# A change to a kernel

A Trainium2 kernel in raw Bass. Each change is traced through the code before it is run; then its result is given, and at the end why.

## The inputs

From the reference program:

~~~python
D_MODEL = 1024
BATCH = 1
SEQ = 512
DEPTH = 1
CHUNK = 64
Q_BLOCK = 128
D_PLE = 256
EPS = 1e-6
RET_HEADS = 4
RET_DK = 128
RET_DV = 128
RET_QK_WIDTH = RET_HEADS * RET_DK
RET_WIDTH = RET_HEADS * RET_DV
DIFF_HEADS = 4
DIFF_DH = 64
DIFF_DV = 2 * DIFF_DH
DIFF_QK_WIDTH = DIFF_HEADS * 2 * DIFF_DH
DIFF_WIDTH = DIFF_HEADS * DIFF_DV
MIX_WIDTH = RET_WIDTH + DIFF_WIDTH
IN_SPLITS = (RET_QK_WIDTH, RET_QK_WIDTH, RET_WIDTH, RET_WIDTH, DIFF_QK_WIDTH, DIFF_QK_WIDTH, DIFF_WIDTH)
IN_COLS = sum(IN_SPLITS)
N_GROUPS = 4
EXPERTS_PER_GROUP = 4
N_EXPERTS = N_GROUPS * EXPERTS_PER_GROUP
TOP_K_INNER = 2
D_EXPERT = 512
kernel_name = "hybrid_retention_diffattn_hmoe_ple"
_drawn_inputs = setup_inputs
def setup_inputs(seed: int = 0) -> dict:
    key = jax.random.key(seed)
    ks = jax.random.split(key, 24)
    f32 = jnp.float32
    nrm = lambda k, shape, s: jax.random.normal(k, shape, f32) * s
    gain = lambda k, shape: 1.0 + 0.01 * jax.random.normal(k, shape, f32)
    return {
        "x": nrm(ks[0], (BATCH, SEQ, D_MODEL), 1.0),
        "p": nrm(ks[1], (DEPTH, BATCH, SEQ, D_PLE), 1.0),
        "norm_mix": gain(ks[2], (DEPTH, D_MODEL)),
        "w_in": nrm(ks[3], (DEPTH, D_MODEL, IN_COLS), D_MODEL ** -0.5),
        "lam_q1": nrm(ks[4], (DEPTH, DIFF_DH), 0.1),
        "lam_k1": nrm(ks[5], (DEPTH, DIFF_DH), 0.1),
        "lam_q2": nrm(ks[6], (DEPTH, DIFF_DH), 0.1),
        "lam_k2": nrm(ks[7], (DEPTH, DIFF_DH), 0.1),
        "diff_subln": gain(ks[8], (DEPTH, DIFF_DV)),
        "w_out": nrm(ks[9], (DEPTH, MIX_WIDTH, D_MODEL), MIX_WIDTH ** -0.5),
        "norm_ffn": gain(ks[10], (DEPTH, D_MODEL)),
        "w_router_group": nrm(ks[11], (DEPTH, D_MODEL, N_GROUPS), D_MODEL ** -0.5),
        "b_router_group": nrm(ks[12], (DEPTH, N_GROUPS), 0.01),
        "w_router_expert": nrm(ks[13], (DEPTH, D_MODEL, N_EXPERTS), D_MODEL ** -0.5),
        "b_router_expert": nrm(ks[14], (DEPTH, N_EXPERTS), 0.01),
        "w_gate": nrm(ks[15], (DEPTH, N_EXPERTS, D_MODEL, D_EXPERT), D_MODEL ** -0.5),
        "w_up": nrm(ks[16], (DEPTH, N_EXPERTS, D_MODEL, D_EXPERT), D_MODEL ** -0.5),
        "w_down": nrm(ks[17], (DEPTH, N_EXPERTS, D_EXPERT, D_MODEL), D_EXPERT ** -0.5),
        "norm_ple": gain(ks[18], (DEPTH, D_MODEL)),
        "w_ple_gate": nrm(ks[19], (DEPTH, D_MODEL, D_MODEL), D_MODEL ** -0.5),
        "w_ple_proj": nrm(ks[20], (DEPTH, D_PLE, D_MODEL), D_PLE ** -0.5),
        "norm_final": gain(ks[21], (D_MODEL,)),
    }
def setup_inputs(seed=0):
    import zlib
    import numpy as np
    out = dict(_drawn_inputs(seed))
    spreads = {}
    factors = {'norm_mix': 3.078,
     'lam_k1': 3.126,
     'lam_q2': 3.169,
     'diff_subln': 8.0,
     'norm_ffn': 5.287,
     'b_router_group': 7.957,
     'b_router_expert': 5.427,
     'norm_ple': 8.0,
     'norm_final': 5.483}
    for name, (base, spread) in spreads.items():
        noise = np.random.default_rng([zlib.crc32(name.encode()), seed]).standard_normal(out[name].shape)
        drawn = base * np.exp(spread * noise) if base else spread * noise
        out[name] = __import__('jax').numpy.asarray(drawn.astype(out[name].dtype))
    for name, factor in factors.items():
        out[name] = (out[name] * factor).astype(out[name].dtype)
    return out
~~~

## The kernel

This version passes the check below. Parts that the changes do not touch are left out, as marked.

~~~python
from contextlib import ExitStack
import numpy as np
import concourse.bass as bass
from concourse import mybir
F32 = mybir.dt.float32
F32R = mybir.dt.float32r
I32 = mybir.dt.int32
U32 = mybir.dt.uint32
ALU = mybir.AluOpType
ACT = mybir.ActivationFunctionType
X = mybir.AxisListType.X
P = 128
SEQ, D = 512, 1024
NT = SEQ // P
KD = D // P
# ... lines 16 to 20 left out
D_PLE = 256
N_GROUPS, PER_GROUP, N_EXPERTS, D_EXPERT = 4, 4, 16, 512
TOP_K = 2
NR = N_GROUPS + N_EXPERTS
# ... lines 25 to 39 stand in the diff
QKV = 512
PARTS = [3072, 2048, 2560, 0, 512, 1024, 1536]
DV, DQ, DKEY, RQ, RK, RV, RG = range(7)
IN_UNITS = 2 * len(PARTS)
OUT_UNITS = D // UC
UNITS = IN_UNITS + OUT_UNITS
NATURAL = (DV, RV, RG)
# ... lines 47 to 54 stand in the diff
def outs_before(u):
    return sum(unit_outs(v) for v in range(u))
# ... lines 57 to 110 left out
def over_blocks(engine, total, step, ahead=0, group=GROUP):
    with engine.Fori(0, (MAX_BLOCKS - 1) // group) as turn:
        def guarded(k):
            b = group * turn + (1 + k)
            with engine.If(b + ahead < total):
                step(b, k, turn)
                if k + 1 < group:
                    guarded(k + 1)
        guarded(0)
def shape_constants():
# ... lines 121 to 132 left out
    src = np.broadcast_to(QUADS * (P * i + tok - SEQ), (P, TOP_K, NT))
    dst = np.broadcast_to(2 * (SEQ * k + P * i + tok - N_PAIRS), (P, TOP_K, NT))
    small = np.concatenate([
        np.eye(P),
        (s < np.arange(P)[None, :]).astype(float),
# ... lines 138 to 144 stand in the diff
    ], 1).astype(np.float32)
    return decay.reshape(P, -1), bias.reshape(P, -1), small
def trunk(nc, x, p, norm_mix, w_in, lam_q1, lam_k1, lam_q2, lam_k2, diff_subln, w_out, norm_ffn,
          w_rg, b_rg, w_re, b_re, w_gate, w_up, w_down, norm_ple, w_ple_gate, w_ple_proj,
          norm_final, decay_tab, bias_tab, small_tab, out):
    ctx = ExitStack()
    with ctx:
        K = 1024
        base = -(-nc.sbuf_base // 32) * 32
        def at(name, kb, shape, dt=F32):
            return nc.alloc_sbuf_tensor_at(name, shape, dt, offset=base + int(kb * K))
# ... lines 156 to 158 left out
        h2 = at("h2", 0, [P, NT, D])
        hT_hi = at("hT_hi", 48, [P, KD, SEQ], F32R)
        hT_lo = at("hT_lo", 108, [P, KD, SEQ], F32R)
        dkT = at("dkT", 64, [P, HEADS, SEQ])
# ... lines 163 to 171 stand in the diff
        hid = at("hid", 71, [P, UC])
        hidT = at("hidT", 72, [P, D_EXPERT // P, BLK])
        y_blk = [at(f"y_blk{i}", kb, [P, D // 2]) for i, kb in enumerate((73, 76, 101.25))]
# ... lines 175 to 184 stand in the diff
        gffn = at("gffn", 99.25, [P, D])
        w_r = at("w_r", 103.25, [P, KD, NR])
        cur = [104.0]
        def tiny(name, shape, dt=F32):
            n = int(np.prod(shape[1:])) * 4
            t = at(name, cur[0], shape, dt)
            cur[0] += -(-n // 32) * 32 / K
            assert cur[0] <= 107.75
            return t
# ... lines 194 to 222 left out
        rstd4 = tiny("rstd4", [P, NT])
        w_top = [tiny(f"w_top{k}", [P, NT]) for k in range(2)]
        src_row = tiny("src_row", [P, GROUPS], I32)
        dst_row = tiny("dst_row", [P, TABLE], I32)
# ... lines 227 to 233 stand in the diff
        rv = at("rv", 148, [P, NT, QKV])
        rg = at("rg", 156, [P, NT, QKV])
        dest = {DQ: dqT, DKEY: dkT, DV: dv, RQ: rqT, RK: rkT, RV: rv, RG: rg}
        decay = at("decay", 164, [P, HEADS, SEQ])
# ... lines 238 to 244 left out
        probsT = [at(f"probsT{i}", 193 + 5 * i, [P, 1280]) for i in range(2)]
        sq_head = at("sq_head", 203.75, [P, NT, P])
# ... lines 247 to 256 stand in the diff
            t = at(name, r0[0], shape, dt)
            r0[0] += -(-int(np.prod(shape[1:])) * 4 // 32) * 32 / K
            assert r0[0] <= 80
# ... lines 260 to 270 stand in the diff
        cand = routing("cand", [P, NT * 5, 4])
        cmin = routing("cmin", [P, NT * 5])
        oh = [routing(f"oh{k}", [P, NT, n, 4]) for k, n in enumerate((5, 4))]
# ... lines 274 to 280 left out
        vd = routing("vd", [P, NT])
# ... lines 282 to 310 stand in the diff
        b_proj = [bank[0], bank[1], bank[7]]
        b_score = bank[2:6]
# ... lines 313 to 318 left out
        def sem(name):
            return ctx.enter_context(nc.semaphore(name))
# ... lines 321 to 325 left out
        s_tab = sem("tables_loaded")
# ... lines 327 to 337 stand in the diff
        s_out = sem("out_stored")
# ... lines 339 to 375 left out
        x1_add = sem("x1_added")
# ... lines 377 to 392 left out
        rows_ready = sem("slot_rows_ready")
        table_ready = sem("block_tables_ready")
        p_T = sem("p_transposed")
        pT_ready = sem("pT_ready")
        ple_done = sem("ple_product_ready")
        ple_ready = sem("ple_evacuated")
        xT_ready = sem("rowsT_ready")
        gu_half_done = sem("gate_up_first_half_done")
        gu_done = sem("gate_up_done")
        sg_ready = sem("silu_ready")
        hid_ready = sem("hidden_ready")
        hidT_ready = sem("hiddenT_ready")
        dn_done = sem("down_done")
        dn_bank_free = sem("down_bank_free")
        y_ready = sem("block_out_ready")
# ... lines 408 to 429 left out
        def _(sp):
            w_in_v = w_in.rearrange("(k p) n -> p k n", p=P)
            w_out_v = w_out.rearrange("(k p) n -> p k n", p=P)
            def load_unit(u):
# ... lines 434 to 436 left out
                if u < IN_UNITS:
                    c = PARTS[u // 2] + UC * (u % 2)
                    src = w_in_v[:, :, c:c + UC]
                else:
                    c = UC * (u - IN_UNITS)
                    src = w_out_v[:, :, c:c + UC]
# ... lines 443 to 446 left out
            sp.dma_start(gmix[:], norm_mix.rearrange("(o n) -> o n", o=1).to_broadcast([P, D])).then_inc(s_gmix, 16)
            for half in range(2):
                ks = slice(half * KD // 2, (half + 1) * KD // 2)
                sp.dma_start(w_raw[0][:, ks, :],
                             w_in_v[:, ks, PARTS[0]:PARTS[0] + UC]).then_inc(s_raw[0] if half else s_half, 16)
# ... lines 452 to 454 left out
            for n, v in enumerate((lam_q1, lam_k1, lam_q2, lam_k2)):
                sp.dma_start(lamv[:, n, :], v.rearrange("(o n) -> o n", o=1).to_broadcast([P, 64])).then_inc(s_lam, 16)
            sp.dma_start(subln_b[:], diff_subln.rearrange("(o n) -> o n", o=1).to_broadcast([P, P])).then_inc(s_late, 16)
# ... lines 458 to 461 left out
            sp.dma_start(gffn[:], norm_ffn.rearrange("(o n) -> o n", o=1).to_broadcast([P, D])).then_inc(s_late, 16)
            sp.dma_start(w_r[:, :, 0:N_GROUPS], w_rg.rearrange("(k p) n -> p k n", p=P)).then_inc(s_late, 16)
            sp.dma_start(w_r[:, :, N_GROUPS:NR], w_re.rearrange("(k p) n -> p k n", p=P)).then_inc(s_late, 16)
            sp.dma_start(b_r[:, 0:N_GROUPS], b_rg.rearrange("(o n) -> o n", o=1).to_broadcast([P, N_GROUPS])).then_inc(s_late, 16)
            sp.dma_start(b_r[:, N_GROUPS:NR], b_re.rearrange("(o n) -> o n", o=1).to_broadcast([P, N_EXPERTS])).then_inc(s_late, 16)
# ... lines 467 to 470 left out
            for u in range(4, UNITS):
# ... lines 472 to 527 stand in the diff
                    r = 2 * (SEQ * k + P * i)
                    sp.dma_start(yg[i][k][:], y_rows[r:r + 2 * P].rearrange("(p q) c -> p (q c)", q=2)).then_inc(s_gather[i], 16)
# ... lines 530 to 536 left out
        def _(pool):
            pool.memset(ones[:], 1.0).then_inc(memsets, 1)
            pool.memset(eps[:], EPS).then_inc(memsets, 1)
            pool.wait_ge(memsets, 2)
            pool.dma_start(y_rows[2 * N_PAIRS:2 * N_PAIRS + 2].rearrange("r (a c) -> (r a) c", c=P),
                           ones[0:2 * HALF // P, :]).then_inc(s_ystored, 16)
            pool.wait_ge(rows_ready, 1)
# ... lines 544 to 547 left out
            def gather(buf, table, first):
                pool.sem_inc(gathers_begun, 1)
                for g in range(2):
                    rows_of = bass.IndirectOffsetOnAxis(ap=table[:, first + g:first + g + 1].bitcast(U32), axis=0)
                    pool.indirect_dma_start(out=rows[buf][:, g, :], out_offset=None, in_=h2_rows,
                                            in_offset=rows_of).then_inc(s_rows[buf], 16)
            def gather_by_column(b, buf, now, n_columns):
                columns(src_now[now], src_row, b, 2)
# ... lines 556 to 562 stand in the diff
                pool.sem_inc(scatters_begun, 1)
                rows_of = bass.IndirectOffsetOnAxis(ap=dst_now[buf][:].bitcast(U32), axis=0)
                pool.indirect_dma_start(out=y_rows, out_offset=rows_of, in_=y_blk[buf][:],
# ... lines 566 to 568 left out
            pool.wait_ge(rows_ready, 2)
            total = pool.value_load(cum_i[0:1, N_EXPERTS - 1:N_EXPERTS], min_val=N_EXPERTS // 2, max_val=MAX_BLOCKS)
            pool.wait_ge(xT_ready, 1)
            gather_by_column(ROW_BUFS, 0, ROW_BUFS, 1)
            def step(b, k, turn):
                pool.wait_ge(xT_ready, b + 1)
                gather_by_column(b + ROW_BUFS, (1 + k) % ROW_BUFS, k % 3, 2 * b)
                scatter(b - 1, k % 2, 2 * b + 1)
# ... lines 577 to 579 left out
        def _(act):
            chain = [0]
            def link(ins):
                chain[0] += 1
                ins.then_inc(act_chain, 1)
                act.wait_ge(act_chain, chain[0])
# ... lines 586 to 604 left out
            def first_split_hi(half):
                ks = slice(half * KD // 2, (half + 1) * KD // 2)
# ... lines 607 to 622 left out
            def evacuate(u, j):
                part, half = u // 2, u % 2
# ... lines 625 to 683 left out
            def x1T_evac(m):
# ... lines 685 to 687 left out
                nc.scalar.activation(x1T[m % 2][:], b_score[m % 4][:, 0:UC].rearrange("p (k t) -> p k t", k=2), ACT.Copy).then_inc(x1T_ready, 1)
            for u in range(OUT_UNITS):
                for i in range(NT):
                    m = NT * u + i
                    act.wait_ge(x1_add, m + 1)
# ... lines 693 to 696 left out
                    if u == OUT_UNITS - 1:
                        act.wait_ge(sum2_ready, i + 1)
                        nc.scalar.activation(rms2[:, i:i + 1], sum2[:, i:i + 1], ACT.Sqrt, bias=eps[:],
                                             scale=1.0 / D).then_inc(rms2_ready, 1)
                    if m:
                        x1T_evac(m - 1)
# ... lines 703 to 715 stand in the diff
                act.wait_ge(gu_done, b + 1)
                nc.scalar.activation(silu_g[:], b_gu[:, 0:UC], ACT.Silu).then_inc(sg_ready, 1)
# ... lines 718 to 729 stand in the diff
            for n in range(2 * NT):
                act.wait_ge(pg_lo, 2 * (n // 2 + 2))
                act.wait_ge(ple_done, n + 1)
                nc.scalar.activation(ple[:, n // 2, (n % 2) * HALF:(n % 2 + 1) * HALF], b_ple[n][:],
                                     ACT.Copy).then_inc(ple_ready, 1)
            def stage6_a(i):
# ... lines 736 to 743 left out
                nc.scalar.activation(rms3[:, i:i + 1], ssq3[:, i:i + 1], ACT.Sqrt, bias=eps[:], scale=1.0 / D).then_inc(rms3_ready, 1)
# ... lines 745 to 763 left out
        def _(dve):
            chain = [0]
            V = nc.vector
            def link(ins):
                chain[0] += 1
                ins.then_inc(dve_chain, 1)
                dve.wait_ge(dve_chain, chain[0])
            def route():
# ... lines 772 to 784 left out
                V.memset(member[:, 0, :], 0.0)
# ... lines 786 to 791 stand in the diff
                link(V.tensor_tensor(lg[:], b_o[:, 0:NT * NR].rearrange("p (t c) -> p t c", t=NT), wide(rstd2[:], NR),
                                     ALU.mult))
                link(V.tensor_tensor(lg[:], lg[:], all_tiles(b_r[:]), ALU.add))
# ... lines 795 to 805 left out
                V.tensor_tensor(prefix[:, 1:], with_last[:, 2:], with_last[:, 0:NT], ALU.add).then_inc(member_ready, 1)
# ... lines 807 to 809 left out
                V.tensor_reduce(vd[:], vpick[:], X, ALU.add).then_inc(vd_ready, 1)
# ... lines 811 to 820 left out
                pairs = slot_f[:].rearrange("p k t -> p (k t)")
# ... lines 822 to 830 left out
                V.tensor_tensor(slot_oh[:], wide(in_blk[:], P), all_pairs(minus_slot), ALU.is_equal).then_inc(slot_oh_ready, 1)
# ... lines 832 to 837 left out
                V.tensor_scalar(src_row[:], b_rows[0], row_offset[:, 0:1], None, ALU.add).then_inc(rows_ready, 1)
                n_grp = 2 * MAX_BLOCKS
# ... lines 840 to 843 left out
                for c in range(QUADS):
                    quad = slice(c * GRP, (c + 1) * GRP)
                    last = V.tensor_scalar(dst_row[quad], of_group[quad, :, c % 2], row_offset[quad, 1:2], None, ALU.add)
# ... lines 847 to 861 stand in the diff
                dve.wait_ge(ve_ready, 1)
                link(V.tensor_scalar(vs[:], ve[:], 1.0, None, ALU.add))
# ... lines 864 to 872 left out
            def normed(i):
# ... lines 874 to 877 left out
                V.scalar_tensor_tensor(xn[i % 2][:], xr[:, i, :], rstd[:, i:i + 1], gmix[:], ALU.mult,
                                       ALU.mult).then_inc(xn_ready, 1)
# ... lines 880 to 887 left out
            def first_split_lo(half):
                ks = slice(half * KD // 2, (half + 1) * KD // 2)
# ... lines 890 to 967 left out
            def mix_split_lo(q):
                dve.wait_ge(mix_hi, q + 1)
                V.tensor_tensor(mix_of(1, q), b_score[q % 4][:], mix_of(0, q).bitcast(F32), ALU.subtract).then_inc(mix_lo, 1)
# ... lines 971 to 981 left out
            for u in range(OUT_UNITS):
                for i in range(NT):
# ... lines 984 to 986 left out
                    V.tensor_tensor(part, b_proj[(P1_OUTS + m) % PROJ_BANKS][:, 0:UC], part, ALU.add).then_inc(x1_add, 1)
                    if u == OUT_UNITS - 1:
                        dve.wait_ge(x1_sq, m + 1)
                        V.tensor_reduce(sum2[:, i:i + 1], ssq2[:, i, :], X, ALU.add).then_inc(sum2_ready, 1)
                        dve.wait_ge(rms2_ready, i + 1)
                        link(V.reciprocal(rstd2[:, i:i + 1], rms2[:, i:i + 1]))
                        V.scalar_tensor_tensor(h2[:, i, :], xr[:, i, :], rstd2[:, i:i + 1], gffn[:], ALU.mult,
                                               ALU.mult).then_inc(h2_ready, 1)
                if u < 2:
# ... lines 996 to 1009 stand in the diff
                        last = V.transpose(hidT[(2 * q + h) * GRP:(2 * q + h + 1) * GRP, :, g * GRP:(g + 1) * GRP],
                                           hid[c * GRP:(c + 1) * GRP, h * P:(h + 1) * P].rearrange("p (d m) -> p m d", m=4))
                last.then_inc(hidT_ready, 1)
            last_block = dve.value_load(cum_i[0:1, N_EXPERTS:], min_val=N_EXPERTS // 2 - 1, max_val=MAX_BLOCKS - 1)
            def evacuate_y(b, buf, fresh=False):
                dve.wait_ge(dn_done, b + 1)
                if not fresh:
                    dve.wait_ge(s_ystored, 16 * b)
                V.tensor_copy(y_blk[buf][:], b_dn[:]).then_inc(y_ready, 1)
            def rows_turned(b, buf, loads):
                dve.wait_ge(s_rows[buf], 32 * loads)
                if not isinstance(b, int) or b:
                    dve.wait_ge(gu_done, b)
# ... lines 1023 to 1028 stand in the diff
            for b in range(2):
                rows_turned(b + 2, b, 2)
# ... lines 1031 to 1033 left out
            def step(b, k, turn):
                rows_turned(b + 3, k % 2, (GROUP // 2) * turn + (k + 4) // 2 + 1)
                hidden(b + 2)
                evacuate_y(b + 1, k % 2)
                hidden_turned(b + 2)
# ... lines 1039 to 1048 left out
            def stage6_a(i):
                dve.wait_ge(s_gather[i], 16 * TOP_K)
                link(V.scalar_tensor_tensor(xr[:, i, :], yg[i][0][:], w_top[0][:, i:i + 1], xr[:, i, :], ALU.mult, ALU.add))
                V.scalar_tensor_tensor(xr[:, i, :], yg[i][1][:], w_top[1][:, i:i + 1], xr[:, i, :], ALU.mult,
                                       ALU.add).then_inc(x2_ready, 1)
# ... lines 1054 to 1062 left out
            def stage6_b(i):
                for q in range(2):
                    half = slice(q * HALF, (q + 1) * HALF)
                    dve.wait_ge(gate_ready, 2 * i + q + 1)
                    link(V.tensor_tensor(yg[i][0][:, half], yg[i][0][:, half], ple[:, i, half], ALU.mult))
                    V.tensor_tensor(xr[:, i, half], xr[:, i, half], yg[i][0][:, half], ALU.add).then_inc(x3_ready, 1)
                dve.wait_ge(x3_sq, 2 * i + 2)
                V.tensor_tensor(sum4[:, i:i + 1], ssq4[:, i, 0:1], ssq4[:, i, 1:2], ALU.add).then_inc(sum4_ready, 1)
                dve.wait_ge(rms4_ready, i + 1)
# ... lines 1072 to 1077 stand in the diff
                                           ALU.mult).then_inc(res_ready, 1)
            for buf in range(ROW_BUFS):
                dve.wait_ge(s_rows[buf], 32 * ((total + (2 * ROW_BUFS - 1 - buf)) // ROW_BUFS))
# ... lines 1081 to 1091 left out
        def _(pe):
            T = nc.tensor
# ... lines 1094 to 1249 left out
            for m in range(NT * OUT_UNITS):
# ... lines 1251 to 1257 left out
                else:
                    pe.wait_ge(x1_add, m - PROJ_BANKS + 1)
# ... lines 1260 to 1262 left out
                if m >= 2:
                    logits(m - 2)
# ... lines 1265 to 1278 stand in the diff
                    last = T.matmul(b_rows[w],
# ... lines 1280 to 1316 stand in the diff
                                            start=(k == 0), stop=(k == KD - 1))
# ... lines 1318 to 1355 stand in the diff
            def x2_transpose(i):
# ... lines 1357 to 1397 left out
~~~

## The check

Each version is built for the chip and then run in the instruction-level simulator with its race detector on. The run must end, and the outputs must be finite and agree with the reference within bounds. A version can fail by a data race, a semaphore race, a deadlock, NaN or inf, wrong values, a read of memory that it has not written, or a refusal by the build. The simulator fills memory that was never written with NaN and refuses most reads of bytes that still belong to an earlier tile. The race detector takes semaphore waits and drains, with what follows from them, as order. Queue order serves between TensorE's matmuls and transposes, except in the row-tile case below; on another engine it does not order a compute instruction's write after an earlier compute instruction's read, whatever the distance. It also counts as data races, when nothing orders them, two engines on one PSUM bank and 32-partition quadrant, reads included; two matmuls from different row tiles of one tiling mode into one bank and quadrant; and two Pool instructions in which different Q7 cores both read or both write the same 16 partitions, the cores being counted from each operand's start partition. A wait on an engine's compute instruction covers its earlier compute instructions. Most reads of SBUF or PSUM bytes last written under another tensor's name are refused, padding included.

## Change 1, to the kernel above

~~~diff
--- before.py
+++ after.py
@@ -25,15 +25,13 @@
 BLK = 64
 GRP = 32
 ROW_BUFS = 2
-LOADS_0 = 8
-LOADS_1 = 64
 GROUP = 6
 MAX_GROUPS = (TOP_K * SEQ - N_EXPERTS) // GRP + N_EXPERTS
 MAX_BLOCKS = GROUP * (-(-(MAX_GROUPS // 2) // GROUP)) + 1
 TABLE = MAX_BLOCKS + 3
 GROUPS = 2 * TABLE
 QUADS = P // GRP
-SMALL = 2 * P + 4 + 64 + GROUPS + 5 + P + 16 + 2
+SMALL = 2 * P + 4 + 64 + GROUPS + 8 + P + 16 + 2
 HALF = D // 2
 N_PAIRS = TOP_K * SEQ
 UC = 256
@@ -47,8 +45,13 @@
 MASKED = -1e30
 ROUND = 1.5 * 2.0 ** 23
 ROUND_GRP = ROUND * GRP
-RING = 3
+GU_AT = [107.75, 155.75, 16]
+DN_AT = [139.75, 187.75, 48, 0]
+N_GU, N_DN = len(GU_AT), len(DN_AT)
+CODE_DN, CODE_E = 8, 128
+NO_GU, NO_DN = 2 * N_GU, 2 * N_DN
 PROJ_BANKS = 3
+GATE_PIECES = 4
 WARM_UP = 24
 def unit_outs(u):
     return NT if u >= IN_UNITS or u // 2 in NATURAL else 2
@@ -138,7 +141,7 @@
         np.tile(np.arange(PER_GROUP), (P, 1)),
         np.tile(np.arange(2 * 32) * GRP, (P, 1)),
         np.tile(np.arange(GROUPS) * GRP + ROUND_GRP, (P, 1)),
-        np.tile(np.arange(RING, N_EXPERTS, RING), (P, 1)),
+        np.tile(np.concatenate([np.arange(N_GU, N_EXPERTS, N_GU), np.arange(N_DN, N_EXPERTS, N_DN)]), (P, 1)),
         np.tile(-(np.arange(P) % GRP), (P, 1)),
         np.stack([src, dst], 3).reshape(P, -1),
         np.concatenate([s // GRP + QUADS * SEQ, s // BLK + 2 * N_PAIRS], 1),
@@ -163,9 +166,10 @@
         dv = at("dv", 72, [P, NT, QKV])
         mix_r = [at(f"mix_r{i}", 48 + 8 * i, [P, HEADS, SEQ], F32R) for i in range(2)]
         mix_d = [at(f"mix_d{i}", 64 + 8 * i, [P, HEADS, SEQ], F32R) for i in range(2)]
-        pT = at("pT", 48, [P, D_PLE // P, SEQ])
-        ple_proj = at("ple_proj", 56, [P, D_PLE // P, D])
-        p_sb = at("p_sb", 16, [P, NT, D_PLE])
+        p_sb = at("p_sb", 60, [P, NT, D_PLE])
+        pT = at("pT", 203.75, [P, D_PLE // P, SEQ])
+        ple_proj = at("ple_proj", 139.75, [P, D_PLE // P, D])
+        gfin = at("gfin", 147.75, [P, D])
         rows = [at(f"rows{i}", 64 + 2 * i, [P, 2, D // QUADS]) for i in range(ROW_BUFS)]
         rowsT = at("rowsT", 68, [P, KD, BLK])
         silu_g = at("silu_g", 70, [P, UC])
@@ -175,10 +179,10 @@
         out_sb = at("out_sb", 76, [P, D])
         xr = at("xr", 80, [P, NT, D])
         small = at("small", 96, [P, SMALL])
-        widths = [P, P, PER_GROUP, 2 * 32, GROUPS, (N_EXPERTS - 1) // RING, P, 4 * NT, 2]
+        widths = [P, P, PER_GROUP, 2 * 32, GROUPS, 8, P, 4 * NT, 2]
         starts = [sum(widths[:n]) for n in range(len(widths))]
         assert sum(widths) == SMALL
-        (ident, tri, iota4, first_slots, grp_marks, iota_ring, minus_slot, pair_rows,
+        (ident, tri, iota4, first_slots, grp_marks, ring_marks, minus_slot, pair_rows,
          row_offset) = [small[:, a:a + w] for a, w in zip(starts, widths)]
         subln_b = at("subln_b", 98.25, [P, P])
         ones = at("ones", 98.75, [P, P])
@@ -227,7 +231,7 @@
         src_now = [tiny(f"src_now{i}", [P, 2], I32) for i in range(3)]
         dst_now = [tiny(f"dst_now{i}", [P, 1], I32) for i in range(3)]
         cum_i = tiny("cum_i", [1, N_EXPERTS + 1], I32)
-        blk_code = tiny("blk_code", [1, MAX_BLOCKS], I32)
+        step_code = tiny("step_code", [1, 3 + MAX_BLOCKS], I32)
         dqT = at("dqT", 124, [P, HEADS, SEQ])
         rqT = at("rqT", 132, [P, HEADS, SEQ])
         rkT = at("rkT", 140, [P, HEADS, SEQ])
@@ -247,10 +251,8 @@
         sq_x1 = at("sq_x1", 205.75, [P, UC])
         lamv = at("lamv", 205.75, [P, 4, 64])
         lam_junk = at("lam_junk", 206.75, [P, 2, 64])
-        gfin = at("gfin", 203.75, [P, D])
-        RING_AT = [107.75, 155.75, 0]
-        ring_gu = [at(f"ring_gu{i}", RING_AT[i], [P, 2, KD, D_EXPERT]) for i in range(RING)]
-        ring_dn = [at(f"ring_dn{i}", RING_AT[i] + 32, [P, D_EXPERT // P, D]) for i in range(RING)]
+        ring_gu = [at(f"ring_gu{i}", kb, [P, 2, KD, D_EXPERT]) for i, kb in enumerate(GU_AT)]
+        ring_dn = [at(f"ring_dn{i}", kb, [P, D_EXPERT // P, D]) for i, kb in enumerate(DN_AT)]
         x1T = [at(f"x1T{i}", 203.75 + i, [P, 2, P]) for i in range(2)]
         r0 = [76.0]
         def routing(name, shape, dt=F32):
@@ -260,11 +262,11 @@
             return t
         ple_gate_raw = at("ple_gate_raw", 155.75, [P, KD, D])
         ple = ple_gate_raw[:, 1:1 + NT, :]
-        ple_hi = [at(f"ple_hi{i}", 16 * i, [P, KD, D // 2], F32R) for i in range(2)]
-        ple_lo = [at("ple_lo0", 32, [P, KD, D // 2], F32R), at("ple_lo1", 187.75, [P, KD, D // 2], F32R)]
-        yg = [[at(f"yg{i}_{k}", 108 + 8 * i + 4 * k, [P, D]) for k in range(2)] for i in range(NT)]
-        x2T_hi = [at(f"x2T_hi{i}", 140 + 8 * i, [P, KD, P], F32R) for i in range(2)]
-        x2T_lo = [at(f"x2T_lo{i}", 144 + 8 * i, [P, KD, P], F32R) for i in range(2)]
+        ple_hi = [at(f"ple_hi{i}", 16 + 16 * i, [P, KD, D // 2], F32R) for i in range(2)]
+        ple_lo = [at(f"ple_lo{i}", kb, [P, KD, D // 2], F32R) for i, kb in enumerate((48, 187.75))]
+        yg = [[at(f"yg{i}_{k}", 107.75 + 8 * i + 4 * k, [P, D]) for k in range(2)] for i in range(NT)]
+        x2T_hi = [at(f"x2T_hi{i}", 8 * i, [P, KD, P], F32R) for i in range(2)]
+        x2T_lo = [at(f"x2T_lo{i}", 4 + 8 * i, [P, KD, P], F32R) for i in range(2)]
         lg = routing("lg", [P, NT, NR])
         best = [routing(f"best{k}", [P, NT, n]) for k, n in enumerate((5, 4))]
         eq = routing("eq", [P, NT * 5, 4])
@@ -282,29 +284,30 @@
         ve = routing("ve", [P, NT])
         vs = routing("vs", [P, NT])
         vr = routing("vr", [P, NT])
-        E = at("E", 42, [P, 2, NT, 4, 4])
-        member = at("member", 42.5, [P, 1 + NT, 16])
-        with_last = at("with_last", 42.875, [P, 2 + NT, 16])
-        prefix = at("prefix", 43.25, [P, 1 + NT, 16])
-        nb_r = at("nb_r", 43.625, [P, 16])
-        nb = at("nb", 43.75, [P, 1 + N_EXPERTS])
-        one17 = at("one17", 43.875, [P, 1 + N_EXPERTS])
-        cum = at("cum", 44, [P, 1 + N_EXPERTS])
-        slots = at("slots", 44.25, [P, NT, 16])
-        slot_e = at("slot_e", 44.5, [P, 2, NT, 16])
-        slot_f = at("slot_f", 45, [P, 2, NT])
-        blk_r = at("blk_r", 45.125, [P, 2 * NT])
-        in_blk = at("in_blk", 45.25, [P, 2 * NT])
+        E = at("E", 50, [P, 2, NT, 4, 4])
+        member = at("member", 50.5, [P, 1 + NT, 16])
+        with_last = at("with_last", 50.875, [P, 2 + NT, 16])
+        prefix = at("prefix", 51.25, [P, 1 + NT, 16])
+        nb_r = at("nb_r", 51.625, [P, 16])
+        nb = at("nb", 51.75, [P, 1 + N_EXPERTS])
+        one17 = at("one17", 51.875, [P, 1 + N_EXPERTS])
+        cum = at("cum", 52, [P, 1 + N_EXPERTS])
+        slots = at("slots", 52.25, [P, NT, 16])
+        slot_e = at("slot_e", 52.5, [P, 2, NT, 16])
+        slot_f = at("slot_f", 53, [P, 2, NT])
+        blk_r = at("blk_r", 53.125, [P, 2 * NT])
+        in_blk = at("in_blk", 53.25, [P, 2 * NT])
         blk_oh = at("blk_oh", 100.5, [P, 2 * NT, GROUPS])
         blk_rows = at("blk_rows", 68, [P, 2, 2 * NT, GROUPS])
         slot_oh = at("slot_oh", 203.75, [P, 2 * NT, P])
-        grp_ge = at("grp_ge", 40, [1, 2 * MAX_BLOCKS, 16])
-        grp_e = at("grp_e", 46, [1, 2 * MAX_BLOCKS])
-        grp_rge = at("grp_rge", 43.25, [1, 2 * MAX_BLOCKS, 5])
-        grp_q = at("grp_q", 46.25, [1, 2 * MAX_BLOCKS])
-        code = [at(f"code{i}", 46.5 + 0.125 * i, [1, MAX_BLOCKS]) for i in range(2)]
-        steps_f = at("steps_f", 45.75, [1, N_EXPERTS])
-        steps_r = at("steps_r", 45.875, [1, N_EXPERTS])
+        grp_ge = at("grp_ge", 48, [1, 2 * MAX_BLOCKS, 16])
+        grp_e = at("grp_e", 54, [1, 2 * MAX_BLOCKS])
+        grp_rge = at("grp_rge", 51.25, [1, MAX_BLOCKS, 8])
+        turns = [at(f"turns{i}", 54.25 + 0.125 * i, [1, MAX_BLOCKS]) for i in range(2)]
+        pair_sum = at("pair_sum", 54.5, [1, MAX_BLOCKS])
+        code = [at(f"code{i}", 54.625 + 0.125 * i, [1, MAX_BLOCKS]) for i in range(3)]
+        steps_f = at("steps_f", 53.75, [1, N_EXPERTS])
+        steps_r = at("steps_r", 53.875, [1, N_EXPERTS])
         h2_rows = nc.dram_tensor("h2_rows", [QUADS * (SEQ + 1), D // QUADS], F32, kind="Internal").ap()
         y_rows = nc.dram_tensor("y_rows", [2 * N_PAIRS + 2, HALF], F32, kind="Internal").ap()
         bank = [ctx.enter_context(nc.psum_tensor(f"bank{i}", [P, 512], F32)) for i in range(8)]
@@ -327,11 +330,14 @@
         s_lam = sem("lambda_vectors_loaded")
         s_raw = [sem(f"unit_loaded{i}") for i in range(2)]
         s_h2 = sem("h2_stored")
-        s_gu = [[sem(f"gate_up_loaded{i}_{half}") for half in range(2)] for i in range(RING)]
-        s_dn = [sem(f"down_loaded{i}") for i in range(RING)]
+        s_gu = [[sem(f"gate_up_loaded{i}_{half}") for half in range(2)] for i in range(N_GU)]
+        s_dn = [sem(f"down_loaded{i}") for i in range(N_DN)]
+        gu_here = sem("gate_up_halves_here")
+        dn_here = sem("downs_here")
+        s_gfin = sem("final_gain_loaded")
         s_pple = sem("ple_input_loaded")
         s_proj = sem("ple_projection_loaded")
-        s_plegate = sem("ple_gate_loaded")
+        s_plegate = [sem(f"ple_gate_loaded{i}") for i in range(GATE_PIECES)]
         s_rows = [sem(f"block_rows_loaded{i}") for i in range(ROW_BUFS)]
         s_ystored = sem("block_out_stored")
         s_gather = [sem(f"expert_rows_gathered{i}") for i in range(NT)]
@@ -472,56 +478,61 @@
                 load_unit(u)
             sp.wait_ge(mix_lo, 2 * HEADS)
             sp.wait_ge(mix_hi, 2 * HEADS)
-            def load_gu(e, slot, half):
+            def load_gu(e, half):
                 ks = slice(half * KD // 2, (half + 1) * KD // 2)
                 for n, w in enumerate((w_gate, w_up)):
-                    src = w[bass.ds(e, 1)].rearrange("o (p h j) f -> p (o h) j f", p=P, h=2)
-                    sp.dma_start(ring_gu[slot][:, n, ks, :], src[:, half]).then_inc(s_gu[slot][half], 16)
-            def load_dn(e, slot):
-                sp.dma_start(ring_dn[slot][:],
-                             w_down[bass.ds(e, 1)].rearrange("o (p j) n -> p (o j) n", p=P)).then_inc(s_dn[slot], 16)
+                    src = w[e].rearrange("(p h j) f -> p h j f", p=P, h=2)
+                    sp.dma_start(ring_gu[e % N_GU][:, n, ks, :], src[:, half]).then_inc(s_gu[e % N_GU][half], 16)
+            def load_dn(e):
+                sp.dma_start(ring_dn[e % N_DN][:],
+                             w_down[e].rearrange("(p j) n -> p j n", p=P)).then_inc(s_dn[e % N_DN], 16)
+            def passed_on(e):
+                for half in range(2):
+                    sp.wait_ge(s_gu[e % N_GU][half], 32 * (e // N_GU + 1))
+                    sp.sem_inc(gu_here, 1)
+                sp.wait_ge(s_dn[e % N_DN], 16 * (e // N_DN + 1))
+                sp.sem_inc(dn_here, 1)
+            def blocks_through(e):
+                return sp.value_load(cum_i[0:1, e:e + 1], min_val=1, max_val=MAX_BLOCKS)
             for e in range(2):
-                load_gu(e, e, 0)
-                load_gu(e, e, 1)
-                load_dn(e, e)
-            sp.wait_ge(x1_add, NT * (OUT_UNITS - 1))
-            sp.dma_start(p_sb[:], p.rearrange("(t p) c -> p t c", p=P)).then_inc(s_pple, 16)
+                load_gu(e, 0)
+                load_gu(e, 1)
+                load_dn(e)
             sp.dma_start(h2_rows[QUADS * SEQ:].rearrange("r (a c) -> (r a) c", c=BLK),
                          small_tab[BLK:BLK + D // BLK, 0:BLK]).then_inc(s_h2, 16)
             for i in range(NT):
                 sp.wait_ge(h2_ready, i + 1)
                 sp.dma_start(h2_rows[QUADS * P * i:QUADS * P * (i + 1)].rearrange("(p c) x -> p (c x)", c=QUADS),
                              h2[:, i, :]).then_inc(s_h2, 16)
+            sp.dma_start(p_sb[:], p.rearrange("(t p) c -> p t c", p=P)).then_inc(s_pple, 16)
+            load_gu(2, 0)
+            load_gu(2, 1)
+            passed_on(0)
             sp.wait_ge(s_h2, 16 * (NT + 1))
+            load_dn(3)
+            sp.wait_ge(table_ready, 1)
             sp.wait_ge(p_T, D_PLE // P)
-            load_gu(2, 2, 0)
-            load_gu(2, 2, 1)
-            sp.wait_ge(table_ready, 1)
-            for buf in range(ROW_BUFS):
-                sp.wait_ge(s_rows[buf], 32)
-            load_dn(2, 2)
-            sp.dma_start(gfin[:], norm_final.rearrange("(o n) -> o n", o=1).to_broadcast([P, D])).then_inc(s_plegate, 16)
-            sp.wait_ge(x1_add, NT * OUT_UNITS)
+            load_dn(2)
+            for e in range(3, N_EXPERTS):
+                passed_on(e - 2)
+                used = blocks_through(e - 3)
+                sp.wait_ge(gu_half_done, used)
+                load_gu(e, 0)
+                sp.wait_ge(gu_done, used)
+                load_gu(e, 1)
+                if e + 1 < N_EXPERTS:
+                    sp.wait_ge(dn_done, used)
+                    load_dn(e + 1)
+            passed_on(N_EXPERTS - 2)
+            sp.wait_ge(dn_done, blocks_through(N_EXPERTS - 4))
             sp.dma_start(ple_proj[:], w_ple_proj.rearrange("(k p) n -> p k n", p=P)).then_inc(s_proj, 16)
-            def blocks_through(e):
-                return sp.value_load(cum_i[0:1, bass.ds(e, 1)], min_val=1, max_val=MAX_BLOCKS)
-            def reload_gu(e, slot):
-                used = blocks_through(e - RING)
-                sp.wait_ge(gu_half_done, used)
-                load_gu(e, slot, 0)
-                sp.wait_ge(gu_done, used)
-                load_gu(e, slot, 1)
-            def reload_dn(e, slot):
-                sp.wait_ge(dn_done, blocks_through(e - RING))
-                load_dn(e, slot)
-            reload_gu(RING, 0)
-            with sp.Fori(0, N_EXPERTS // RING - 1) as turn:
-                for n in range(RING):
-                    reload_gu(RING * turn + (RING + 1 + n), (n + 1) % RING)
-                    reload_dn(RING * turn + (RING + n), n)
-            reload_dn(N_EXPERTS - 1, 0)
-            sp.wait_ge(dn_done, blocks_through(N_EXPERTS - 3))
-            sp.dma_start(ple_gate_raw[:], w_ple_gate.rearrange("(k p) n -> p k n", p=P)).then_inc(s_plegate, 16)
+            sp.wait_ge(gu_done, blocks_through(N_EXPERTS - 3))
+            for c in range(GATE_PIECES):
+                ks = slice(c * KD // GATE_PIECES, (c + 1) * KD // GATE_PIECES)
+                sp.dma_start(ple_gate_raw[:, ks, :],
+                             w_ple_gate.rearrange("(k p) n -> p k n", p=P)[:, ks, :]).then_inc(s_plegate[c], 16)
+            sp.dma_start(gfin[:], norm_final.rearrange("(o n) -> o n", o=1).to_broadcast([P, D])).then_inc(s_gfin, 16)
+            passed_on(N_EXPERTS - 1)
             sp.wait_ge(s_ystored, 16 * (blocks_through(N_EXPERTS - 1) + 1))
             for i in range(NT):
                 for k in range(TOP_K):
@@ -556,7 +567,7 @@
                 pool.wait_ge(column_ready, n_columns)
                 gather(buf, src_now[now], 0)
             def scatter(b, buf, n_columns):
-                pool.wait_ge(y_ready, b + 2)
+                pool.wait_ge(y_ready, b + 3)
                 pool.wait_ge(s_ystored, 16 * (b + 1))
                 columns(dst_now[buf], dst_row, b, 1)
                 pool.wait_ge(column_ready, n_columns)
@@ -703,13 +714,13 @@
                 if u < 2:
                     split_hi(IN_UNITS + 2 + u)
             x1T_evac(NT * OUT_UNITS - 1)
-            for c in range(D_PLE // P):
-                act.wait_ge(p_T, c + 1)
-                nc.scalar.activation(pT[:, c, :], b_score[c][:], ACT.Copy).then_inc(pT_ready, 1)
             act.wait_ge(gsub_ready, 1)
             nc.scalar.activation(gexp[:], gsub[:], ACT.Exp).then_inc(gexp_ready, 1)
             act.wait_ge(vd_ready, 1)
             nc.scalar.activation(ve[:], vd[:], ACT.Exp).then_inc(ve_ready, 1)
+            for c in range(D_PLE // P):
+                act.wait_ge(p_T, c + 1)
+                nc.scalar.activation(pT[:, c, :], b_score[c][:], ACT.Copy).then_inc(pT_ready, 1)
             act.wait_ge(table_ready, 1)
             total = act.value_load(cum_i[0:1, N_EXPERTS - 1:N_EXPERTS], min_val=N_EXPERTS // 2, max_val=MAX_BLOCKS)
             def silu(b):
@@ -718,12 +729,12 @@
             link(nc.scalar.activation(warm[:], eps[:], ACT.Silu))
             silu(0)
             def step(b, k, turn):
-                act.wait_ge(hid_ready, b)
+                act.wait_ge(hid_ready, b + 1)
                 silu(b)
             over_blocks(act, total, step)
-            act.wait_ge(s_plegate, 32)
-            act.wait_ge(dn_done, act.value_load(cum_i[0:1, N_EXPERTS - 2:N_EXPERTS - 1], min_val=1, max_val=MAX_BLOCKS))
+            act.wait_ge(gu_done, act.value_load(cum_i[0:1, N_EXPERTS - 2:N_EXPERTS - 1], min_val=1, max_val=MAX_BLOCKS))
             for k in range(KD):
+                act.wait_ge(s_plegate[k * GATE_PIECES // KD], 16)
                 for q in range(2):
                     nc.scalar.activation(ple_hi[q][:, k, :], ple_gate_raw[:, k, q * HALF:(q + 1) * HALF], ACT.Copy,
                                          scale=gple[:, k:k + 1]).then_inc(pg_hi, 1)
@@ -786,6 +797,7 @@
                 V.memset(with_last[:, 0:2, :], 0.0)
                 V.memset(prefix[:, 0, :], 0.0)
                 V.memset(nb[:, 0:1], 0.0)
+                V.memset(step_code[:, 0:2], NO_GU + NO_DN * CODE_DN)
                 link(V.memset(one17[:], 1.0))
                 dve.wait_ge(s_const, 16)
                 dve.wait_ge(lg_done, NT * OUT_UNITS)
@@ -847,15 +859,19 @@
                 last.then_inc(rows_ready, 1)
                 link(V.tensor_reduce(grp_e[:], grp_ge[:], X, ALU.add))
                 link(V.tensor_scalar(grp_e[:], grp_e[:], float(N_EXPERTS - 1), None, ALU.min))
-                link(V.tensor_tensor(grp_rge[:], grp_e[:].unsqueeze(2).to_broadcast([1, n_grp, 5]),
-                                     iota_ring[0:1].unsqueeze(1).to_broadcast([1, n_grp, 5]), ALU.is_ge))
-                link(V.tensor_reduce(grp_q[:], grp_rge[:], X, ALU.add))
                 e_of = grp_e[:].rearrange("o (b g) -> o b g", g=2)
-                q_of = grp_q[:].rearrange("o (b g) -> o b g", g=2)
-                link(V.scalar_tensor_tensor(code[0][:], e_of[:, :, 0], float(LOADS_0 + LOADS_1), e_of[:, :, 1], ALU.add, ALU.add))
-                link(V.scalar_tensor_tensor(code[1][:], q_of[:, :, 0], float(LOADS_0 - 2 * RING), code[0][:], ALU.mult, ALU.add))
-                V.scalar_tensor_tensor(blk_code[:], q_of[:, :, 1], float(LOADS_1), code[1][:],
+                first, second = e_of[:, :, 0], e_of[:, :, 1]
+                V.tensor_tensor(pair_sum[:], first, second, ALU.add)
+                link(V.tensor_tensor(grp_rge[:], first.unsqueeze(2).to_broadcast([1, MAX_BLOCKS, 8]),
+                                     ring_marks[0:1].unsqueeze(1).to_broadcast([1, MAX_BLOCKS, 8]), ALU.is_ge))
+                V.tensor_reduce(turns[0][:], grp_rge[:, :, 0:5], X, ALU.add)
+                V.tensor_reduce(turns[1][:], grp_rge[:, :, 5:8], X, ALU.add)
+                link(V.scalar_tensor_tensor(code[0][:], second, float(CODE_E), pair_sum[:], ALU.mult, ALU.add))
+                link(V.scalar_tensor_tensor(code[1][:], pair_sum[:], float(CODE_DN), code[0][:], ALU.mult, ALU.add))
+                link(V.scalar_tensor_tensor(code[2][:], turns[0][:], -2.0 * N_GU, code[1][:], ALU.mult, ALU.add))
+                V.scalar_tensor_tensor(step_code[:, 2:2 + MAX_BLOCKS], turns[1][:], -2.0 * N_DN * CODE_DN, code[2][:],
                                        ALU.mult, ALU.add).then_inc(table_ready, 1)
+            def pair_weights():
                 dve.wait_ge(gexp_ready, 1)
                 link(V.tensor_reduce(gsum[:], gexp[:], X, ALU.add))
                 link(V.reciprocal(g_w[:], gsum[:]))
@@ -996,14 +1012,16 @@
                     split_lo(IN_UNITS + 2 + u)
             route()
             total = dve.value_load(cum_i[0:1, N_EXPERTS - 1:N_EXPERTS], min_val=N_EXPERTS // 2, max_val=MAX_BLOCKS)
-            dve.sem_inc(y_ready, 1)
+            dve.sem_inc(y_ready, 2)
+            dve.sem_inc(hid_ready, 1)
+            dve.sem_inc(hidT_ready, 1)
             def hidden(b):
                 dve.wait_ge(sg_ready, b + 1)
                 if not isinstance(b, int) or b:
-                    dve.wait_ge(hidT_ready, b)
+                    dve.wait_ge(hidT_ready, b + 1)
                 V.tensor_tensor(hid[:], silu_g[:], b_gu[:, UC:2 * UC], ALU.mult).then_inc(hid_ready, 1)
             def hidden_turned(b):
-                dve.wait_ge(hid_ready, b + 1)
+                dve.wait_ge(hid_ready, b + 2)
                 for c in range(QUADS):
                     q, g = divmod(c, 2)
                     for h in range(2):
@@ -1023,6 +1041,7 @@
                 V.transpose(rowsT[:].rearrange("p k (g s) -> p g k s", g=2),
                             rows[buf][:].rearrange("p g (d k) -> p g k d", k=KD)).then_inc(xT_ready, 1)
             rows_turned(0, 0, 1)
+            pair_weights()
             rows_turned(1, 1, 1)
             hidden(0)
             hidden_turned(0)
@@ -1072,6 +1091,8 @@
                 link(V.reciprocal(rstd4[:, i:i + 1], rms4[:, i:i + 1]))
                 if i:
                     dve.wait_ge(s_out, 32 * i)
+                else:
+                    dve.wait_ge(s_gfin, 16)
                 for q in range(2):
                     half = slice(q * HALF, (q + 1) * HALF)
                     V.scalar_tensor_tensor(out_sb[:, half], xr[:, i, half], rstd4[:, i:i + 1], gfin[:, half], ALU.mult,
@@ -1265,14 +1286,15 @@
             x1_transpose(NT * OUT_UNITS - 1)
             logits(NT * OUT_UNITS - 2)
             logits(NT * OUT_UNITS - 1)
-            pe.wait_ge(s_pple, 16)
-            for c in range(D_PLE // P):
-                for t in range(NT):
-                    last = T.transpose(b_score[c][:, t * P:(t + 1) * P], p_sb[:, t, c * P:(c + 1) * P], ident)
-                last.then_inc(p_T, 1)
+            def kept_warm(n):
+                for _ in range(n):
+                    T.matmul(b_proj[2][:, 0:P], ones[:], ones[:], start=True, stop=True)
+            pe.wait_ge(x1_add, NT * OUT_UNITS)
+            kept_warm(14)
             pe.wait_ge(member_ready, 1)
             T.matmul(b_rank[:, 0:80], ones[:], prefix[:].rearrange("p i e -> p (i e)"), start=True, stop=False)
             T.matmul(b_rank[:, 0:64], tri, member[:, 1:].rearrange("p i e -> p (i e)"), start=False, stop=True).then_inc(rank_done, 1)
+            kept_warm(14)
             for w in range(2):
                 pe.wait_ge(slot_oh_ready, 1 + w)
                 for n in range(2 * NT):
@@ -1280,37 +1302,32 @@
                                     slot_oh[:, n, :], blk_rows[:, w, n, :],
                                     start=(n == 0), stop=(n == 2 * NT - 1))
                 last.then_inc(rows_done, 1)
-            pe.wait_ge(pT_ready, 2)
-            pe.wait_ge(table_ready, 1)
+            pe.wait_ge(s_pple, 16)
+            for c in range(D_PLE // P):
+                for t in range(NT):
+                    last = T.transpose(b_score[c][:, t * P:(t + 1) * P], p_sb[:, t, c * P:(c + 1) * P], ident)
+                last.then_inc(p_T, 1)
+            kept_warm(8)
+            pe.wait_ge(rows_ready, 1)
             total = pe.value_load(cum_i[0:1, N_EXPERTS - 1:N_EXPERTS], min_val=N_EXPERTS // 2, max_val=MAX_BLOCKS)
-            ANY = [(0, 0), (0, 1), (1, 1), (1, 2), (2, 2), (2, 0)]
-            def step_code(b):
-                code = pe.value_load(blk_code[0:1, bass.ds(b, 1)], min_val=LOADS_0 + LOADS_1, max_val=8 * LOADS_1 - 1)
-                return code % LOADS_0, [code // LOADS_0 % (LOADS_1 // LOADS_0), code // LOADS_1]
-            def in_slots(b, products, pairs):
-                pair, loads = step_code(b)
-                def one_of(pairs):
-                    if len(pairs) == 1:
-                        products(pairs[0], loads)
-                        return
-                    first, rest = pairs[:len(pairs) // 2], pairs[len(pairs) // 2:]
-                    with pe.If(pair < 2 * rest[0][0] + (rest[0][0] != rest[0][1])):
-                        one_of(first)
+            def one_of(products, number, n, pair=0):
+                with pe.If(number == pair):
+                    products((pair // 2, (pair + 1) // 2 % n))
+                if pair + 1 < 2 * n:
                     with pe.Else():
-                        one_of(rest)
-                one_of(pairs)
+                        one_of(products, number, n, pair + 1)
             def column_tiles(slots):
                 if slots[0] == slots[1]:
                     return [(q, 0, BLK, slots[0]) for q in range(2)]
                 return [(q, g * GRP, GRP, slots[g]) for g in range(2) for q in range(2)]
-            def gate_up(b, pairs=ANY):
-                def products(slots, loads):
-                    pe.wait_ge(xT_ready, b + 1)
+            def gate_up(turn, code):
+                last_expert = code // CODE_E
+                def products(slots):
+                    pe.wait_ge(xT_ready, turn)
+                    pe.wait_ge(hid_ready, turn)
                     for k in range(KD):
                         if k % (KD // 2) == 0:
-                            pe.wait_ge(s_gu[slots[0]][k // (KD // 2)], 32 * loads[0])
-                            if slots[1] != slots[0]:
-                                pe.wait_ge(s_gu[slots[1]][k // (KD // 2)], 32 * loads[1])
+                            pe.wait_ge(gu_here, 2 * last_expert + (1 + k // (KD // 2)))
                         for q, t, n, s in column_tiles(slots):
                             last = T.matmul(b_gu[q * BLK + t:q * BLK + t + n, :], rowsT[:, k, t:t + n],
                                             ring_gu[s][:, :, k, q * UC:(q + 1) * UC],
@@ -1318,38 +1335,41 @@
                         if k == KD // 2 - 1:
                             last.then_inc(gu_half_done, 1)
                     last.then_inc(gu_done, 1)
-                in_slots(b, products, pairs)
-            def down(b, pairs=ANY):
-                def products(slots, loads):
-                    pe.wait_ge(hidT_ready, b + 1)
-                    pe.wait_ge(y_ready, b + 1)
-                    pe.wait_ge(s_dn[slots[0]], 16 * loads[0])
-                    if slots[1] != slots[0]:
-                        pe.wait_ge(s_dn[slots[1]], 16 * loads[1])
+                one_of(products, code % CODE_DN, N_GU)
+            def down(turn, code):
+                last_expert = code // CODE_E
+                def products(slots):
+                    pe.wait_ge(hidT_ready, turn)
+                    pe.wait_ge(y_ready, turn)
+                    pe.wait_ge(dn_here, last_expert + 1)
                     for kf in range(D_EXPERT // P):
                         for q, t, n, s in column_tiles(slots):
                             last = T.matmul(b_dn[q * BLK + t:q * BLK + t + n, :], hidT[:, kf, t:t + n],
                                             ring_dn[s][:, kf, q * (D // 2):(q + 1) * (D // 2)],
                                             start=(kf == 0), stop=(kf == D_EXPERT // P - 1))
                     last.then_inc(dn_done, 1)
-                in_slots(b, products, pairs)
-            gate_up(0, pairs=[(0, 0), (0, 1)])
-            def step(b, k, turn):
-                pe.wait_ge(hid_ready, b)
-                gate_up(b)
-                down(b - 1)
-            over_blocks(pe, total, step, group=1)
-            down(total - 1, pairs=[(0, 0), (2, 0)])
+                one_of(products, code // CODE_DN % (CODE_E // CODE_DN), N_DN)
+            def code_of(entry):
+                return pe.value_load(step_code[0:1, bass.ds(entry, 1)], min_val=0, max_val=N_EXPERTS * CODE_E - 1)
+            with pe.Fori(0, MAX_BLOCKS + 2) as turn:
+                with pe.If(turn < total + 2):
+                    with pe.If(turn < total + 1):
+                        gate_up(turn, code_of(turn + 1))
+                    down(turn, code_of(turn))
+                    with pe.If(turn < 1):
+                        pe.wait_ge(table_ready, 1)
+                        kept_warm(8)
             def ple_product(n):
                 t, q = n // 2, n % 2
                 if n == 5:
-                    pe.wait_ge(y_ready, total + 1)
+                    pe.wait_ge(y_ready, total + 2)
                 if n >= 6:
                     pe.wait_ge(ple_ready, n - 5)
                 for c in range(D_PLE // P):
                     last = T.matmul(b_ple[n][:], pT[:, c, t * P:(t + 1) * P], ple_proj[:, c, q * HALF:(q + 1) * HALF],
                                     start=(c == 0), stop=(c == D_PLE // P - 1))
                 last.then_inc(ple_done, 1)
+            pe.wait_ge(pT_ready, 2)
             pe.wait_ge(s_proj, 16)
             for n in range(2 * NT):
                 ple_product(n)
~~~

### Trace

1. The diff in order.
   - Constants: `SMALL` takes 8 ring marks instead of 5. The ring splits into `GU_AT` (3 slots) and `DN_AT` (4 slots), with new codes.
   - `p_sb`, `pT`, `ple_proj`, `gfin`, `ple_hi`, `ple_lo`, `yg` and `x2T_*` move.
   - `blk_code` becomes `step_code`. The routing scratch moves from 40..47 to 48..55 KiB.
   - `gu_here`, `dn_here`, `s_gfin` and four `s_plegate` are new.
   - SP's loader is unrolled, with `passed_on`.
   - Pool and ACT wait counts shift by one. ACT evacuates `pT` after the exponentials.
   - DVE builds `step_code`, runs `pair_weights()` later and pre-increments `y_ready`, `hid_ready` and `hidT_ready`.
   - PE gains `kept_warm`, transposes p later and runs one `Fori` over turns.

2. Space. `GROUPS` = 56, so `SMALL` = 128+128+4+64+56+8+128+16+2 = 534 words = 2136 bytes. From 96 KiB it ends at 98.09, below `subln_b` at 98.25. `step_code` has 28 words, 112 bytes padded to 128; `blk_code` had 100 padded to 128. The tiny area does not grow.

3. Ring bytes. gate/up slots cover 107.75..139.75, 155.75..187.75 and 16..48. down slots cover 139.75..155.75, 187.75..203.75, 48..64 and 0..16. Does slot 3 of down hit `h2`? `load_dn(3)` follows `sp.wait_ge(s_h2, 16 * (NT + 1))`, so all stores of `h2` have landed. Down slot 2 covers the scratch and `p_sb`; it follows `table_ready` 1 and `p_T` 2. Both close.

4. Scratch at 48..55 lies over `mix_r[0]`. `route()` follows the last `x1_add`, whose operand is the last PE product; matmuls finish in order, so the reads of `mix_r` are over. `grp_rge` is 25*8*4 = 800 bytes from 52480, ending at 53280, and covers the first 32 bytes of `cum` (53248). The old 1000-byte one also covered `cum`, after its last use in the printed lines. It comes after a linked reduction. Closed.

5. Encoding. Let e0 and e1 be a block's experts. The final code is (e0+e1) - 6*(e0//3) + 8*((e0+e1) - 8*(e0//4)) + 128*e1. For e0=4, e1=5: 9-6=3, pair 3, slots (1,2); 9-8=1, pair 1, down slots (0,1). Both are right. Entries 0 and 1 hold 6+64 = 70: 70%8 = 6 and 70//8%16 = 8, so no branch is taken. Entry 27 is unwritten. The largest read is entry total+1, at most 26. `pair_sum` is covered by the link of `grp_rge`, both `turns` by the link of `code[0]`. Closed.

6. PE turns. `gate_up(turn, code_of(turn + 1))` handles block turn-1, and `down(turn, code_of(turn))` handles block turn-2. The last turn, total+1, does only down of block total-1. `hid_ready` starts at 1, so block 1 in turn 2 waits for 2, which is hidden(0). `hidT_ready` in turn 2 waits for 2, which is hidden_turned(0). `y_ready` starts at 2 and turn 3 waits for 3, the evacuation of block 0. Pool's `b + 3` and ACT's `b + 1` match. Counts agree.

7. `pT` at 203.75..207.75 overlies `slot_oh`. ACT waits on `p_T`, whose transposes follow the row matmuls in PE order, so those reads are complete. `pe.wait_ge(pT_ready, 2)` now stands after the loop; whether `b_gu` shares bank 2 or 3 is decided by lines left out. The same holds for `kept_warm` in bank 7 beside the readers of `b_rank` and `b_rows`.

8. Semaphore reuse in the ring. Before `load_gu(e)` comes `passed_on(e - 2)`, so slot e%3's earlier load, e-3, has reached its full count. `load_dn(e + 1)` reuses the slot of e-3, also passed. The Trainium skill's warning about two DMAs in flight on one semaphore is met here, as only full totals are awaited.

9. Does SP's progress fit what PE waits for? In iteration e, SP does `passed_on(e - 2)`, leaving `gu_here` = 2(e-1). It then waits for `gu_half_done` and `gu_done` at `used` = blocks through e-3, and then `sp.wait_ge(dn_done, used)`. Only iteration e+1 runs `passed_on(e - 1)`.

   For `gu_done`: PE runs block used-1 in turn `used`. Its last expert is at most e-2, so it needs `gu_here` 2(e-2)+2 = 2e-2, which is present. This wait passes.

10. For `dn_done`: down of block used-1 is in turn used+1. In that turn PE first runs gate_up of block `used`, the next block. If that block holds expert e-1, the line `pe.wait_ge(gu_here, 2 * last_expert + (1 + k // (KD // 2)))` needs 2(e-1)+1 = 2e-1, while the count is 2e-2. PE queues in order, so down of block used-1 is never issued. SP stays on `dn_done`, and `passed_on(e - 1)` lies behind it.

    Loading is not the issue: the weights of e-1 were requested an iteration earlier, but the announcement is stuck.

11. A case with numbers: expert 0 has 3 groups of 32 and expert 1 has 2. The blocks are (0,0), (0,1), (1,2). At e=3, `used` = 2 and `gu_here` = 4 after `passed_on(1)`. PE in turn 3 does gate_up of block 2 with last expert 2, needing `gu_here` 5. SP needs `dn_done` 2, which comes from down of block 1 later in turn 3. A cycle.

12. Do the inputs reach it? 1024 pairs over 16 experts average 64 each, so an expert has mostly 2 groups (up to 64 pairs) or 3. The cycle needs, for some e in 3..14, expert e-2 with 2 groups starting in the second half of a block, or with 1 group. Experts 1..12 are candidates, and about half the starts are odd. Missing it at all twelve is unlikely. `e=15` has no such wait. The old loader had no announcement stage, since PE waited on the DMA semaphores themselves.

13. Late tail. `ple_proj` and `gfin` overlay down slot 0, whose last expert is 12, awaited by `dn_done` through 12. The gate pieces at 155.75 overlay gate/up slot 1, last expert 13, awaited by `gu_done`. These close.

14. Weighing. The cycle between `dn_done` on SP and `gu_here` on PE does not depend on timing, only on group counts that the inputs almost surely give. The bank questions of step 7 rest on unseen lines and rank below. The forecast is a deadlock early in the expert loop.

Verdict before the run: it deadlocks (chance of passing: 8 in 100).

### Result

The version deadlocked.

~~~text
DeadlockException: Deadlock detected!
simulate(): machine quiescent with 42 timeline(s) still parked — deadlock:
  core 0 I-1504: parked on SemWait { wait: SyncWait { sync_type: semaphore, id: 202, ant_name: Some("gate_up_done"), wait_mode: sem_ge_reg, wait_value: None, wait_reg: Some("Activation_tmp_1500") }, receive_overhead_ns: 8 }
  core 0 I-2380: parked on SemWait { wait: SyncWait { sync_type: semaphore, id: 202, ant_name: Some("gate_up_done"), wait_mode: sem_ge_reg, wait_value: None, wait_reg: Some("DVE_tmp_2365") }, receive_overhead_ns: 7 }
  core 0 I-404: parked on SemWait { wait: SyncWait { sync_type: semaphore, id: 206, ant_name: Some("down_done"), wait_mode: sem_ge_reg, wait_value: None, wait_reg: Some("SP_tmp_load_cum_i_129_388") }, receive_overhead_ns: 0 }
  core 0 I-4829: parked on SemWait { wait: SyncWait { sync_type: semaphore, id: 123, ant_name: Some("gate_up_halves_here"), wait_mode: sem_ge_reg, wait_value: None, wait_reg: Some("PE_tmp_4826") }, receive_overhead_ns: 29 }
[cut]
~~~

## Trying a fix

Steps 10 and 11 found this: SP is parked on `down_done`, PE on `gate_up_halves_here`, and `gate_up_done` starves Activation and DVE. The listing is cut. `passed_on(e - 1)` must precede the `dn_done` wait of iteration e; its loads are already queued, and overlap survives.

~~~diff
--- before.py
+++ after.py
@@ -514,6 +514,6 @@
             sp.wait_ge(p_T, D_PLE // P)
             load_dn(2)
+            passed_on(1)
             for e in range(3, N_EXPERTS):
-                passed_on(e - 2)
                 used = blocks_through(e - 3)
                 sp.wait_ge(gu_half_done, used)
@@ -521,8 +521,8 @@
                 sp.wait_ge(gu_done, used)
                 load_gu(e, 1)
+                passed_on(e - 1)
                 if e + 1 < N_EXPERTS:
                     sp.wait_ge(dn_done, used)
                     load_dn(e + 1)
-            passed_on(N_EXPERTS - 2)
             sp.wait_ge(dn_done, blocks_through(N_EXPERTS - 4))
             sp.dma_start(ple_proj[:], w_ple_proj.rearrange("(k p) n -> p k n", p=P)).then_inc(s_proj, 16)
~~~

Before `dn_done`, `gu_here` is now 2e, enough for expert e-1; each expert is still announced once, in order, and before its slot's semaphores are reused. A cycle would remain only if e-2 and e-1 both had one group, at most 32 pairs each against a mean of 64, which is improbable. The larger risk is a hidden PSUM collision from `kept_warm` or the moved `pT_ready` wait, resting on lines left out. Chance of passing: 77 in 100.

The patched version passed the check.

The run confirms that this cycle is gone on these inputs; the patched version was not run on a chip. The patch cures it, but not for all counts: by the code, one-group experts `e - 2` and `e - 1`, the first of them in the second half of a block, likely still cause a hang, at the `dn_done` wait in the loop or, for `e` = 15, at the one after it. It gives up requesting down of `e + 1` before the weights of `e - 1` have landed.

## Why change 1 failed

The rule comes from the code: each engine runs its own stream in order, so SP has to announce every expert that PE's earlier work needs before it waits for work queued behind that use. The old loader was protected because PE waited on the DMA semaphores directly.

By the code, if e-2 and e-1 each have one group and e-2 starts in a second half, block `used` is (e-1, e) and needs 2e+1 against the patched version's 2e: likely still a hang, not run.

A chip would hang on the first cycle too; the Trainium skill's page on debugging hangs lists unsatisfiable semaphore waits as a cause.

The trace in hindsight. Steps 10 and 11 decided it, and they hold.

Step 12 rested on an estimate of group counts; the result shows that the inputs do reach a cycle, though not at which expert. Step 7 rested on left-out lines about the banks of `b_gu`, `b_rank` and `b_rows`; the patched version leaves the lines it questions alone and passes the check, which settles them for the checker only.

To carry over. When one queue both announces loads and waits for their consumers, check at each of its waits that the counts already announced cover every product queued ahead of the awaited one, including a block shared by two experts.
